# A change to a kernel

A Trainium2 kernel in Tile. Each change is traced through the code before it is run; then its result is given, and at the end why.

## The inputs

From the reference program:

~~~python
D_MODEL = 1024
BATCH = 1
SEQ = 512
DEPTH = 2
CHUNK = 64
N_BRANCH = 4
BRANCH_WIDTH = D_MODEL // N_BRANCH
RET_HEADS = 4
RET_DV = BRANCH_WIDTH // RET_HEADS
RET_DK = RET_DV // 2
ATT_HEADS = 4
ATT_DH = BRANCH_WIDTH // ATT_HEADS
ATT_LEFT_CHUNKS = 8
ATT_MAX_REL = 128
GLA_HEADS = 4
GLA_DV = BRANCH_WIDTH // GLA_HEADS
GLA_DK = GLA_DV // 2
GLA_GATE_RANK = 16
GLA_GATE_TAU = 16.0
S5_GROUP = 16
S5_GROUPS = BRANCH_WIDTH // S5_GROUP
S5_STATE = 64
D_FF = ((8 * D_MODEL // 3 + 255) // 256) * 256
DEEPNORM_ALPHA = (2.0 * DEPTH) ** 0.25
DEEPNORM_BETA = (8.0 * DEPTH) ** -0.25
LN_EPS = 1e-5
IN_SIZES = (
    RET_HEADS * RET_DK, RET_HEADS * RET_DK, RET_HEADS * RET_DV, RET_HEADS * RET_DV,
    ATT_HEADS * ATT_DH, ATT_HEADS * ATT_DH, ATT_HEADS * ATT_DH,
    GLA_HEADS * GLA_DK, GLA_HEADS * GLA_DK, GLA_HEADS * GLA_DV, GLA_HEADS * GLA_DV,
    GLA_GATE_RANK,
    BRANCH_WIDTH,
)
IN_WIDTH = sum(IN_SIZES)
~~~

The reference program's inputs, by name, type and shape:

~~~text
x: float32 [1, 512, 1024]
w_in: float32 [2, 1024, 2576]
gla_w_a: float32 [2, 16, 128]
gla_b_a: float32 [2, 128]
att_rel_bias: float32 [2, 4, 257]
s5_lambda_re: float32 [2, 16, 64]
s5_lambda_im: float32 [2, 16, 64]
s5_log_dt: float32 [2, 16]
s5_b_re: float32 [2, 16, 64, 16]
s5_b_im: float32 [2, 16, 64, 16]
s5_c_re: float32 [2, 16, 16, 64]
s5_c_im: float32 [2, 16, 16, 64]
s5_d: float32 [2, 256]
s5_w_glu: float32 [2, 256, 256]
s5_b_glu: float32 [2, 256]
w_gate: float32 [2, 4, 1024, 1024]
b_gate: float32 [2, 4, 1024]
w_branch: float32 [2, 4, 256, 1024]
w_out: float32 [2, 1024, 1024]
ln1_g: float32 [2, 1024]
ln1_b: float32 [2, 1024]
w_ffn_gate: float32 [2, 1024, 2816]
w_ffn_up: float32 [2, 1024, 2816]
w_ffn_down: float32 [2, 2816, 1024]
ln2_g: float32 [2, 1024]
ln2_b: float32 [2, 1024]
~~~

## The kernel

This version passes the check below.

~~~python
import math
from contextlib import ExitStack
import numpy as np
import concourse.bass as bass
import concourse.tile as tile
from concourse import mybir
from concourse._compat import with_exitstack
F32 = mybir.dt.float32
F32R = mybir.dt.float32r
AF = mybir.ActivationFunctionType
ALU = mybir.AluOpType
AX = mybir.AxisListType
P = 128
S = 512
D = 1024
L = 2
NB = 4
CH = 64
NF = 22
DFF = NF * P
ALPHA = (2.0 * L) ** 0.25
EPS = 1e-5
TWO_PI = 2.0 * math.pi
MAGIC = 12582912.0
C_ID, C_PERM, C_M, C_MASK, C_IND, C_HALF = 0, 128, 256, 384, 640, 642
C_N = 644
S_BG, S_D, S_BGLU, S_LR, S_LI, S_LDT, S_FAR = 0, 32, 34, 36, 44, 52, 60
S_LN = 64
S_N = 96
BUFS = {"a": 49, "sg": 6, "acc": 8}
PARAM = dict(LAG=2, AHEAD=4, N1=6, N2=9, N3=9, G1=4, G2=8, G3=8, G4=8)
def bc(ap, shape):
    return ap.broadcast_to(shape)
@with_exitstack
def trunk_kernel(ctx: ExitStack, tc: tile.TileContext, xn, xt, wt, w2, wbr, wo, wgu, wdn,
                 cst, rot, dtab, par, nbias, wa, sb, sc, wglu, lng, lnb, out):
    LAG, AHEAD, N1, N2, N3, G1, G2, G3, G4 = (
        PARAM[k] for k in ("LAG", "AHEAD", "N1", "N2", "N3", "G1", "G2", "G3", "G4"))
    nc = tc.nc
    V, G, A, T, SP = nc.vector, nc.gpsimd, nc.scalar, nc.tensor, nc.sync
    def pool(name, bufs, **kw):
        return ctx.enter_context(tc.tile_pool(name=name, bufs=bufs, **kw))
    cp = pool("cp", 1)
    wp = pool("wp", 3)
    sm = pool("sm", 2)
    ap_ = pool("ap", 49)
    psm = pool("psm", 3, space=bass.MemoryType.PSUM)
    psx = pool("psx", 5, space=bass.MemoryType.PSUM)
    dr = pool("dr", 1, space=bass.MemoryType.DRAM)
    uid = [0]
    def nm(s):
        uid[0] += 1
        return f"{s}{uid[0]}"
    def slot(s, dt=F32, tag="a"):
        n = nm(s)
        return ap_.tile([P, 512], dt, tag=tag, name=n, bufs=BUFS[tag])
    def mm_ps(s):
        n = nm(s)
        return psm.tile([P, 512], F32, tag="mm", name=n)
    def mx_ps(s):
        n = nm(s)
        return psx.tile([P, 512], F32, tag="mx", name=n)
    def split(h, l, src):
        A.copy(h, src)
        V.tensor_tensor(l, src, h.bitcast(F32), ALU.subtract)
    def split_slots(s, src, tags=("a", "a")):
        h, l = slot(s + "h", F32R, tags[0]), slot(s + "l", F32R, tags[1])
        split(h, l, src)
        return h, l
    def three(pairs):
        (ah, al), (bh, bl) = pairs
        return ((ah, bh), (ah, bl), (al, bh))
    XH = cp.tile([P, 8, S], F32R, name="XH")
    XL = cp.tile([P, 8, S], F32R, name="XL")
    def load_x(k):
        r = slot("xr")
        SP.dma_start(r, xt[:, k, :])
        split(XH[:, k, :], XL[:, k, :], r)
    ct = cp.tile([P, C_N], F32, name="ct")
    pt = cp.tile([P, L, S_N], F32, name="pt")
    ident = ct[:, C_ID:C_ID + P]
    perm = ct[:, C_PERM:C_PERM + P]
    mlat = ct[:, C_M:C_M + P]
    mask = ct[:, C_MASK:C_MASK + 256]
    ind = ct[:, C_IND:C_IND + 2]
    mhalf = ct[:, C_HALF:C_HALF + 1]
    hb = cp.tile([P, L, 36], F32, name="hb")
    NJ = 8 * L
    mag = cp.tile([P, NJ], F32, name="mag")
    cfr = cp.tile([P, NJ], F32, name="cfr")
    cfi = cp.tile([P, NJ], F32, name="cfi")
    EAr = cp.tile([P, NJ, 16], F32, name="EAr")
    EAi = cp.tile([P, NJ, 16], F32, name="EAi")
    EBr = cp.tile([P, NJ, 32], F32, name="EBr")
    EBi = cp.tile([P, NJ, 32], F32, name="EBi")
    def s5_constants():
        SP.dma_start(ct, cst)
        SP.dma_start(pt, par)
        G.tensor_scalar(hb, pt[:, :, 0:36], 0.5, None, ALU.mult)
        def tt(o, a, b, op):
            V.tensor_tensor(o, a, b, op)
        def t16(s):
            n = nm(s)
            return cp.tile([P, NJ], F32, name=n)
        lr, li, dt = t16("lr"), t16("li"), t16("dt")
        for l in range(L):
            o = slice(8 * l, 8 * l + 8)
            V.tensor_copy(lr[:, o], pt[:, l, S_LR:S_LR + 8])
            V.tensor_copy(li[:, o], pt[:, l, S_LI:S_LI + 8])
            A.activation(dt[:, o], pt[:, l, S_LDT:S_LDT + 8], AF.Exp)
        ld, th = t16("ld"), t16("th")
        tt(ld, lr, dt, ALU.mult)
        tt(th, li, dt, ALU.mult)
        A.activation(mag, ld, AF.Exp)
        n9 = 9 * NJ
        w = [slot("s5w") for _ in range(3)]
        thk, kf, kh, sn, t1, pr, pi = (w[i // 3][:, n9 * (i % 3):n9 * (i % 3) + n9] for i in range(7))
        for k in range(9):
            V.tensor_scalar(thk[:, NJ * k:NJ * k + NJ], th, float(2 ** k), None, ALU.mult)
        V.tensor_scalar(kf, thk, 1.0 / TWO_PI, None, ALU.mult)
        V.tensor_scalar(kf, kf, MAGIC, None, ALU.add)
        V.tensor_scalar(kf, kf, -MAGIC, None, ALU.add)
        V.tensor_scalar(kh, kf, MAGIC * 4096.0, None, ALU.add)
        V.tensor_scalar(kh, kh, -MAGIC * 4096.0, None, ALU.add)
        tt(kf, kf, kh, ALU.subtract)
        c1 = 6.28125
        c2 = float(np.float32(np.round((TWO_PI - c1) * 2 ** 21) / 2 ** 21))
        c3 = float(np.float32(TWO_PI - c1 - c2))
        for c in (c1, c2, c3):
            for kk in (kh, kf):
                V.scalar_tensor_tensor(thk, kk, -c, thk, ALU.mult, ALU.add)
        V.tensor_scalar(thk, thk, 3.1415925, -3.1415925, ALU.min, ALU.max)
        A.activation(pi, thk, AF.Sin)
        A.activation(sn, thk, AF.Sin, scale=0.5)
        tt(t1, sn, sn, ALU.mult)
        V.tensor_scalar(pr, t1, -2.0, 1.0, ALU.mult, ALU.add)
        nr, ni, den = t16("nr"), t16("ni"), t16("den")
        a1 = t1[:, 0:NJ]
        tt(nr, mag, pr[:, 0:NJ], ALU.mult)
        V.tensor_scalar(nr, nr, -1.0, None, ALU.add)
        tt(ni, mag, pi[:, 0:NJ], ALU.mult)
        tt(den, lr, lr, ALU.mult)
        tt(a1, li, li, ALU.mult)
        tt(den, den, a1, ALU.add)
        V.reciprocal(den, den)
        tt(cfr, nr, lr, ALU.mult)
        tt(a1, ni, li, ALU.mult)
        tt(cfr, cfr, a1, ALU.add)
        tt(cfr, cfr, den, ALU.mult)
        tt(cfi, ni, lr, ALU.mult)
        tt(a1, nr, li, ALU.mult)
        tt(cfi, cfi, a1, ALU.subtract)
        tt(cfi, cfi, den, ALU.mult)
        u = slot("s5u")
        for (er, ei, k0, lv) in ((EBr, EBi, 0, 5), (EAr, EAi, 5, 4)):
            G.memset(er[:, :, 0:1], 1.0)
            G.memset(ei[:, :, 0:1], 0.0)
            for k in range(lv):
                n = 2 ** k
                sh = [P, NJ, n]
                c = bc(pr[:, NJ * (k0 + k):NJ * (k0 + k + 1)].unsqueeze(2), sh)
                s = bc(pi[:, NJ * (k0 + k):NJ * (k0 + k + 1)].unsqueeze(2), sh)
                uu = u[:, 0:NJ * n].rearrange("p (j n) -> p j n", n=n)
                G.tensor_tensor(uu, ei[:, :, 0:n], s, ALU.mult)
                G.tensor_tensor(er[:, :, n:2 * n], er[:, :, 0:n], c, ALU.mult)
                G.tensor_tensor(er[:, :, n:2 * n], er[:, :, n:2 * n], uu, ALU.subtract)
                G.tensor_tensor(uu, ei[:, :, 0:n], c, ALU.mult)
                G.tensor_tensor(ei[:, :, n:2 * n], er[:, :, 0:n], s, ALU.mult)
                G.tensor_tensor(ei[:, :, n:2 * n], ei[:, :, n:2 * n], uu, ALU.add)
    esp = dr.tile([NJ, 2, P, 512], F32, name="esp")
    def s5_table(jj):
        v3 = lambda a: a.rearrange("p (a b) -> p a b", b=32)
        s3 = [P, 16, 32]
        er, ei, tm, tn = slot("er"), slot("ei"), slot("et"), slot("et")
        ar, ai = (bc(x[:, jj, :].unsqueeze(2), s3) for x in (EAr, EAi))
        br_, bi_ = (bc(x[:, jj:jj + 1, :], s3) for x in (EBr, EBi))
        G.tensor_tensor(v3(er), ar, br_, ALU.mult)
        G.tensor_tensor(v3(tm), ai, bi_, ALU.mult)
        G.tensor_tensor(er, er, tm, ALU.subtract)
        SP.dma_start(esp[jj, 0], er)
        G.tensor_tensor(v3(ei), ar, bi_, ALU.mult)
        G.tensor_tensor(v3(tn), ai, br_, ALU.mult)
        G.tensor_tensor(ei, ei, tn, ALU.add)
        SP.dma_start(esp[jj, 1], ei)
    def wload(src, n=1024):
        r = wp.tile([P, 1024], F32, tag="wr", name=nm("wr"))
        SP.dma_start(r[:, :n], src)
        h = wp.tile([P, 1024], F32R, tag="wh", name=nm("wh"))
        l = wp.tile([P, 1024], F32R, tag="wl", name=nm("wl"))
        with tc.high_priority():
            split(h[:, :n], l[:, :n], r[:, :n])
        return h, l
    def gemm_t(src, s, late=None):
        return gemm_ts([src], s, late)[0]
    def gemm_ts(srcs, s, late=None):
        wl = [wload(x) for x in srcs]
        pss = [mm_ps(s) for _ in srcs]
        for (t0, t1) in (((0, 384), (384, S)) if late else ((0, S),)):
            if t0:
                late()
            for (h, l), ps in zip(wl, pss):
                n = 0
                for w, xx in ((h, XH), (h, XL), (l, XH)):
                    for k in range(8):
                        T.matmul(ps[:, t0:t1], w[:, P * k:P * k + P], xx[:, k, t0:t1],
                                 start=(n == 0), stop=(n == 23))
                        n += 1
        return pss
    def gemm_n(srcs, width, pre=None, late=None):
        pss = [mm_ps("gn") for _ in range(3)] + [mx_ps("gn")]
        ws = []
        def prod(c, t):
            h, l = ws[c]
            for kk in range(2):
                k = 2 * c + kk
                for j, (xx, w) in enumerate(((XH, h), (XL, h), (XH, l))):
                    T.matmul(pss[t][:, :width], xx[:, k, P * t:P * t + P],
                             w[:, kk * width:(kk + 1) * width],
                             start=(k == 0 and j == 0), stop=(k == 7 and j == 2))
        for c in range(4):
            if pre:
                pre(2 * c)
                pre(2 * c + 1)
            ws.append(wload(srcs[c], 2 * width))
            for t in range(3 if late and c < 3 else 4):
                prod(c, t)
            if late and c == 2:
                late()
                for c_ in range(3):
                    prod(c_, 3)
        return pss
    def layer_norm(l, w_, xh, pss, gt, bt, t, last):
        st = sm.tile([P, 2, 6], F32, tag="st", name=nm("st"))
        mv = sm.tile([P, 2], F32, tag="mv", name=nm("mv"))
        ve = sm.tile([P, 1], F32, tag="ve", name=nm("ve"))
        rs = sm.tile([P, 1], F32, tag="rs", name=nm("rs"))
        for h in range(2):
            V.scalar_tensor_tensor(xh[h], xh[h], ALPHA, pss[h], ALU.mult, ALU.add)
            V.bn_stats(st[:, h, :], xh[h])
        V.bn_aggr(mv, st)
        V.tensor_scalar(ve, mv[:, 1:2], EPS, None, ALU.add)
        G.tensor_tensor(rs, ve, mhalf, ALU.pow)
        for h in range(2):
            o = slice(512 * h, 512 * h + 512)
            V.tensor_scalar(xh[h], xh[h], mv[:, 0:1], rs, ALU.subtract, ALU.mult)
            if last:
                V.tensor_tensor(xh[h], xh[h], gt[h], ALU.mult)
                V.tensor_tensor(xh[h], xh[h], bt[h], ALU.add)
                SP.dma_start(out[P * t:P * t + P, o], xh[h])
        def rest():
            tp = [mx_ps("tp") for _ in range(2)]
            xf = [slot("xf") for _ in range(2)]
            for h in range(2):
                for k in range(4):
                    cols = slice(P * k, P * k + P)
                    T.transpose(tp[h][:, cols], xh[h][:, cols], ident)
            for h in range(2):
                for k in range(4):
                    cols = slice(P * k, P * k + P)
                    o = S_LN + 16 * w_ + 4 * h + k
                    g, b = pt[:, l, o:o + 1], pt[:, l, o + 8:o + 9]
                    if h:
                        V.tensor_scalar(xf[h][:, cols], tp[h][:, cols], g, b, ALU.mult, ALU.add)
                    else:
                        A.activation(xf[h][:, cols], tp[h][:, cols], AF.Identity, bias=b, scale=g)
            for h in range(2):
                split(XH[:, 4 * h:4 * h + 4, P * t:P * t + P], XL[:, 4 * h:4 * h + 4, P * t:P * t + P],
                      xf[h].rearrange("p (k c) -> p k c", c=P))
                G.tensor_tensor(xh[h], xh[h], gt[h], ALU.mult)
                G.tensor_tensor(xh[h], xh[h], bt[h], ALU.add)
        return rest
    def proj_ln(l, w_, lh, ll, nk, wsrc, kl, xh, gt, bt, last):
        pss = [[(mm_ps if 2 * t + h < 3 else mx_ps)("pj") for h in range(2)] for t in range(4)]
        ws = {}
        def prod(k, t, halves=(0, 1)):
            h_, l_ = ws[k]
            for j, (a, w) in enumerate(((lh[k], h_), (ll[k], h_), (lh[k], l_))):
                for h in halves:
                    T.matmul(pss[t][h], a[:, P * t:P * t + P], w[:, 512 * h:512 * h + 512],
                             start=(k == 0 and j == 0), stop=(k == nk - 1 and j == 2))
        for k in range(nk - kl):
            ws[k] = wload(wsrc[k])
            for t in range(4):
                prod(k, t)
        for k in range(nk - kl, nk):
            ws[k] = wload(wsrc[k])
        rest = None
        for t in range(4):
            for h in range(2):
                for k in range(nk - kl, nk):
                    prod(k, t, (h,))
            if rest and not last:
                rest()
            rest = layer_norm(l, w_, xh[t], pss[t], gt, bt, t, last)
        return rest
    def ln_params(l, which):
        r = []
        for s, src in (("lg", lng), ("lb", lnb)):
            r.append([slot(s), slot(s)])
            for h in range(2):
                SP.dma_start(r[-1][h], bc(src[l, which][None, 512 * h:512 * h + 512], [P, 512]))
        return r
    def silu_of(ps):
        t, s = slot("st"), slot("sg")
        A.activation(t, ps, AF.Tanh, scale=0.5)
        V.scalar_tensor_tensor(s, t, 1.0, ps, ALU.add, ALU.mult)
        return s
    def head_norm(src, o):
        src3, o3, sh = (x.rearrange("p (a e) -> p a e", e=64) if x is not None else [P, 8, 64]
                        for x in (src, o, None))
        m = sm.tile([P, 8], F32, tag="hm", name=nm("hm"))
        v = sm.tile([P, 8], F32, tag="hv", name=nm("hv"))
        r = sm.tile([P, 8], F32, tag="hr", name=nm("hr"))
        q = slot("hq")
        V.tensor_reduce(m, src3, axis=AX.X, op=ALU.add)
        V.scalar_tensor_tensor(o3, bc(m.unsqueeze(2), sh), -1.0 / 64, src3, ALU.mult, ALU.add)
        A.activation(q, o, AF.Square)
        V.tensor_reduce(v, q.rearrange("p (a e) -> p a e", e=64), axis=AX.X, op=ALU.add)
        V.tensor_scalar(v, v, 1.0 / 64, EPS, ALU.mult, ALU.add)
        G.tensor_tensor(r, v, bc(mhalf, [P, 8]), ALU.pow)
        V.tensor_tensor(o3, o3, bc(r.unsqueeze(2), sh), ALU.mult)
        yield
    def attention(l, q, k, v, br):
        far = pt[:, l, S_FAR:S_FAR + 4]
        nbs, brs_, pr = [], [], {}
        for p in range(2):
            nb = slot("nb")
            nbs.append(nb.rearrange("p (e c) -> p e c", e=2))
            SP.dma_start(nbs[p], nbias[l, :, 2 * p:2 * p + 2, :])
            brs_.append((slot("brh", F32R), slot("brl", F32R)))
        yield
        def scores(h, t):
            p, e = h // 2, h % 2
            rw = slice(64 * e, 64 * e + 64)
            w = P * (t + 1)
            ps = mx_ps("as")
            for j, (a, b) in enumerate(three((q[p], k[p]))):
                T.matmul(ps[:, :w], a[rw, P * t:P * t + P], b[rw, 0:w],
                         start=(j == 0), stop=(j == 2))
            x = slot("pp")
            lo = max(0, P * (t - 1))
            V.scalar_tensor_tensor(x[:, lo:w], ps[:, lo:w], 0.125,
                                   nbs[p][:, e, 256 - (w - lo):256], ALU.mult, ALU.add)
            if lo:
                A.activation(x[:, :lo], ps[:, :lo], AF.Identity, bias=far[:, h:h + 1], scale=0.125)
            m = sm.tile([P, 1], F32, tag="am", name=nm("am"), bufs=4)
            s = sm.tile([P, 1], F32, tag="as", name=nm("as"), bufs=4)
            V.tensor_reduce(m, x[:, :w], axis=AX.X, op=ALU.max, negate=True)
            A.activation(x[:, :w], x[:, :w], AF.Exp, bias=m, accum_out=s)
            V.reciprocal(s, s)
            V.tensor_scalar(x[:, :w], x[:, :w], s, None, ALU.mult)
            pr[h, t] = x
        def transposed(h, s_):
            w = S - P * s_
            ps = mx_ps("at")
            for t in range(s_, 4):
                T.transpose(ps[:, P * (t - s_):P * (t - s_) + P],
                            pr[h, t][:, P * s_:P * s_ + P], ident)
            h_, l_ = slot("pth", F32R), slot("ptl", F32R)
            split(h_[:, :w], l_[:, :w], ps[:, :w])
            return h_[:, :w], l_[:, :w]
        for t in range(4):
            scores(0, t)
            yield
        for h in range(4):
            p, e = h // 2, h % 2
            rw = slice(64 * e, 64 * e + 64)
            po, prev = mx_ps("ao"), None
            for s_ in range(5):
                cur = transposed(h, s_) if s_ < 4 else None
                if s_ < 4:
                    yield
                    if h < 3:
                        scores(h + 1, s_)
                        yield
                if prev:
                    for j, (a, b) in enumerate(three((v[s_ - 1], prev))):
                        T.matmul(po[:, P * (s_ - 1):S], a[:, P * p:P * p + P], b,
                                 start=(s_ == 1 and j == 0), stop=(s_ == 4 and j == 2))
                    yield
                prev = cur
            split(brs_[p][0][rw, :], brs_[p][1][rw, :], po[rw, :])
            br[p] = brs_[p]
            yield
    def rotary(ps, ctab, stab):
        f = slot("rf")
        A.copy(f, ps)
        sw = mx_ps("rs")
        T.matmul(sw, perm, f, start=True, stop=True)
        a, b = slot("ra"), slot("rb")
        V.tensor_tensor(b, sw, stab, ALU.mult)
        V.tensor_tensor(a, f, ctab, ALU.mult)
        V.tensor_tensor(a, a, b, ALU.add)
        return split_slots("rq", a)
    def spread(hl, order):
        x = dr.tile([3, P, 512], F32, name=nm("spr"))
        for i in range(3):
            SP.dma_start(x[i], hl[order[i]].bitcast(F32))
        return x
    def stack(x, r0):
        r, y = slot("skr"), slot("stk", F32R)
        SP.dma_start(r[0:96, :], x[:, r0:r0 + 32, :])
        A.copy(y[0:96, :], r[0:96, :])
        return y
    def retention(q, k, v, gate2, br):
        dt = slot("dt")
        SP.dma_start(dt, dtab)
        qs, ks = {}, {}
        for h in range(4):
            qs[h], ks[h] = stack(q, 32 * h), stack(k, 32 * h)
        yield
        def scores(h, s_):
            w = S - P * s_
            ps = mx_ps("rs")
            T.matmul(ps[:, :w], ks[h][0:96, P * s_:P * s_ + P], qs[h][0:96, P * s_:S],
                     start=True, stop=True)
            f = slot("rsf")
            V.tensor_tensor(f[:, 0:P], ps[:, 0:P], dt[:, P * h:P * h + P], ALU.mult)
            sh, sl = slot("rsh", F32R), slot("rsl", F32R)
            split(sh[:, 0:P], sl[:, 0:P], f[:, 0:P])
            if s_ < 3:
                split(sh[:, P:w], sl[:, P:w], ps[:, P:w])
            st[h, s_] = sh[:, :w], sl[:, :w]
        st, todo = {}, [(h, s_) for h in range(4) for s_ in range(4)]
        for _ in range(2):
            scores(*todo.pop(0))
            yield
        for p in range(2):
            ot = slot("ot")
            for e in range(2):
                h = 2 * p + e
                po = mx_ps("ro")
                for s_ in range(4):
                    if todo:
                        scores(*todo.pop(0))
                        yield
                    for j, (a, b) in enumerate(three((v[s_], st.pop((h, s_))))):
                        T.matmul(po[:, P * s_:S], a[:, P * p:P * p + P], b,
                                 start=(s_ == 0 and j == 0), stop=(s_ == 3 and j == 2))
                    yield
                A.copy(ot[64 * e:64 * e + 64, :], po[64 * e:64 * e + 64, :])
                yield
            ps = mx_ps("rn")
            for t in range(4):
                T.transpose(ps[:, P * t:P * t + P], ot[:, P * t:P * t + P], ident)
            o = slot("ro")
            yield from head_norm(ps, o)
            ps = mx_ps("hn")
            for t in range(4):
                T.transpose(ps[:, P * t:P * t + P], o[:, P * t:P * t + P], ident)
            f = slot("hf")
            V.scalar_tensor_tensor(f, ps, 0.5, gate2[p], ALU.mult, ALU.mult)
            br[p] = split_slots("br", f)
            yield
    def gla_in(pss):
        gk, gv = slot("gk"), []
        ga = sm.tile([P, 4, 32], F32, tag="ga", name=nm("ga"))
        G.memset(ga[:, :, 16:32], 1.0)
        for t in range(4):
            A.copy(gk[:, P * t:P * t + P], pss[t][:, 0:P])
            A.copy(ga[:, t, 0:16], pss[t][:, 384:400])
            g = slot("gv", F32R)
            split(g[:, 0:256], g[:, 256:512], pss[t][:, 128:384])
            gv.append(g)
        return gk, ga, gv
    def gla(l, gk, ga, gv, qf, gate2, br):
        wa_t = slot("wa")
        SP.dma_start(wa_t[0:32, 0:P], wa[l])
        yield
        ps = mx_ps("ga")
        for t in range(4):
            T.transpose(ps[0:32, P * t:P * t + P], ga[:, t, :], ident)
        gat = slot("gat")
        A.copy(gat[0:32, :], ps[0:32, :])
        q = []
        for e in range(2):
            h, l_ = slot("qh", F32R), slot("ql", F32R)
            v4 = [a.rearrange("p (t e c) -> p t e c", e=2, c=64) for a in (h, l_, qf)]
            G.memset(v4[0][:, :, 1 - e, :].bitcast(F32), 0.0)
            G.memset(v4[1][:, :, 1 - e, :].bitcast(F32), 0.0)
            split(v4[0][:, :, e, :], v4[1][:, :, e, :], v4[2][:, :, e, :])
            q.append((h, l_))
        yield
        z = mx_ps("gz")
        for t in range(4):
            T.matmul(z[:, P * t:P * t + P], gat[0:32, P * t:P * t + P], wa_t[0:32, 0:P],
                     start=True, stop=True)
        e, la = slot("ge"), slot("la")
        A.activation(e, z, AF.Abs)
        A.activation(e, e, AF.Exp, scale=-1.0)
        A.activation(e, e, AF.Ln, bias=1.0)
        V.scalar_tensor_tensor(la, z, 0.0, e, ALU.min, ALU.subtract)
        yield
        ps = mx_ps("gs")
        T.matmul(ps, mlat, la, start=True, stop=True)
        A.activation(e, ps, AF.Exp)
        V.tensor_tensor(e, e, gk, ALU.mult)
        ps = mx_ps("gl")
        for t in range(4):
            T.matmul(ps[:, 2 * t:2 * t + 2], la[:, P * t:P * t + P], ind, start=True, stop=True)
        gc = sm.tile([P, 8], F32, tag="gc", name=nm("gc"))
        A.activation(gc, ps[:, 0:8], AF.Exp)
        kdh = split_slots("kd", e)
        yield
        o, po, prev, sts = [], None, None, {}
        for t in range(5):
            if t < 4:
                s = slot("gs")
                for e_ in range(2):
                    c = 2 * t + e_
                    rw = slice(64 * e_, 64 * e_ + 64)
                    ps = mx_ps("gu")
                    for j, (a, b0) in enumerate(((kdh[0], 0), (kdh[0], 256), (kdh[1], 0))):
                        T.matmul(ps[:, 0:256], a[rw, P * t:P * t + P], gv[t][rw, b0:b0 + 256],
                                 start=(j == 0), stop=(j == 2))
                    cur = s[:, 256 * e_:256 * e_ + 256]
                    V.tensor_tensor(cur, ps[:, 0:256], mask, ALU.mult)
                    if prev is not None:
                        V.scalar_tensor_tensor(cur, prev, gc[:, c:c + 1], cur, ALU.mult, ALU.add)
                    prev = cur
                sts[t] = split_slots("gs", s)
                yield
            if t > 0:
                u = t - 1
                if u % 2 == 0:
                    po = mx_ps("go")
                n = 0
                for e_ in range(2):
                    cols = slice(256 * e_, 256 * e_ + 256)
                    for a, b in three((q[e_], sts[u])):
                        T.matmul(po[:, 256 * (u % 2):256 * (u % 2) + 256], a[:, P * u:P * u + P],
                                 b[:, cols], start=(n == 0), stop=(n == 5))
                        n += 1
                yield
                if u % 2:
                    f = slot("go")
                    yield from head_norm(po, f)
                    o.append(f)
        for p in range(2):
            ps = mx_ps("hn")
            for t in range(4):
                c = 256 * (t % 2) + P * p
                T.transpose(ps[:, P * t:P * t + P], o[t // 2][:, c:c + P], ident)
            f = slot("hf")
            V.scalar_tensor_tensor(f, ps, 0.5, gate2[p], ALU.mult, ALU.mult)
            br[p] = split_slots("br", f)
            yield
    def s5(l, us, uspr, br):
        bst = []
        for c in range(4):
            r, b = slot("sbr"), slot("sbs", F32R)
            SP.dma_start(r[0:96, :], sb[l, :, 512 * c:512 * c + 512])
            A.copy(b[0:96, :], r[0:96, :])
            V.tensor_tensor(b[64:96, :], r[64:96, :], b[64:96, :].bitcast(F32), ALU.subtract)
            bst.append(b)
        c_f, cc, t_ = slot("scf"), slot("scc"), slot("sct")
        SP.dma_start(c_f, sc[l])
        sh3 = [P, 8, 32]
        cv = lambda a, i: a.rearrange("p (i j c) -> p i j c", i=2, c=32)[:, i]
        fr = bc(cfr[:, 8 * l:8 * l + 8].unsqueeze(2), sh3)
        fi = bc(cfi[:, 8 * l:8 * l + 8].unsqueeze(2), sh3)
        G.tensor_tensor(cv(cc, 0), cv(c_f, 0), fr, ALU.mult)
        G.tensor_tensor(cv(t_, 0), cv(c_f, 1), fi, ALU.mult)
        G.tensor_tensor(cv(cc, 0), cv(cc, 0), cv(t_, 0), ALU.subtract)
        G.tensor_tensor(cv(cc, 1), cv(c_f, 0), fi, ALU.mult)
        G.tensor_tensor(cv(t_, 1), cv(c_f, 1), fr, ALU.mult)
        V.scalar_tensor_tensor(cv(cc, 1), cv(cc, 1), -1.0, cv(t_, 1), ALU.mult, ALU.subtract)
        yield
        yg, tabs, xs, py, ust = [], {}, {}, {}, {}
        def load_table(j):
            ust[j] = stack(uspr[j // 4], 32 * (j % 4))
            tabs[j] = (slot("er"), slot("ei"))
            for x in range(2):
                SP.dma_start(tabs[j][x], esp[8 * l + j, x])
        def inputs(j):
            u0, g0 = 32 * (j % 4), j // 4
            cpd = slot("cpd", F32R)
            G.memset(cpd.bitcast(F32), 0.0)
            cp4 = cpd.rearrange("p (s i c) -> p s i c", s=2, i=2)
            csrc = cc.rearrange("p (i j c) -> p i j c", i=2, c=32)[:, :, j]
            split(cp4[:, 0, :, u0:u0 + 32], cp4[:, 1, :, u0:u0 + 32], csrc)
            vv = []
            u = ust.pop(j)
            for i in range(2):
                ps = mx_ps("sv")
                c0 = 256 * (j % 2) + P * i
                T.matmul(ps, bst[j // 2][0:96, c0:c0 + P], u[0:96, :], start=True, stop=True)
                vv.append(ps)
            er, ei = tabs[j]
            m1, m2, m3, m4 = (slot("sm") for _ in range(4))
            V.tensor_tensor(m1, vv[0], er, ALU.mult)
            V.tensor_tensor(m4, vv[0], ei, ALU.mult)
            V.tensor_tensor(m2, vv[1], ei, ALU.mult)
            V.tensor_tensor(m3, vv[1], er, ALU.mult)
            V.tensor_tensor(m1, m1, m2, ALU.add)
            V.tensor_tensor(m3, m3, m4, ALU.subtract)
            return cp4, m1, m2, m3, m4
        def states(j, cp4, m1, m2, m3, m4):
            er, ei = tabs.pop(j)
            mg = bc(mag[:, 8 * l + j:8 * l + j + 1], [P, 512])
            V.tensor_tensor_scan(m2, mg, m1, 0.0, ALU.mult, ALU.add)
            V.tensor_tensor_scan(m4, mg, m3, 0.0, ALU.mult, ALU.add)
            V.tensor_tensor(m1, er, m2, ALU.mult)
            V.tensor_tensor(m3, ei, m4, ALU.mult)
            V.tensor_tensor(m1, m1, m3, ALU.subtract)
            V.tensor_tensor(m3, er, m4, ALU.mult)
            V.tensor_tensor(er, ei, m2, ALU.mult)
            V.tensor_tensor(m3, m3, er, ALU.add)
            xs[j] = cp4, split_slots("xr", m1), split_slots("xi", m3)
        def outputs(j):
            g0 = j // 4
            if j % 4 == 0:
                py[g0] = mx_ps("sy")
            cp4, xr, xi = xs.pop(j)
            for i, xx in enumerate((xr, xi)):
                for n, (a, b) in enumerate(three(((0, 1), xx))):
                    T.matmul(py[g0], cp4[:, a, i, :], b, start=(j % 4 == 0 and i == 0 and n == 0),
                             stop=(j % 4 == 3 and i == 1 and n == 2))
            if j % 4 == 3:
                y, q, th = slot("sy"), slot("sq"), slot("sth")
                d = pt[:, l, S_D + g0:S_D + g0 + 1]
                for u, z in ((us[g0][1], py[g0]), (us[g0][0], y)):
                    V.scalar_tensor_tensor(y, u.bitcast(F32), d, z, ALU.mult, ALU.add)
                A.activation(q, y, AF.Square)
                V.tensor_scalar(q, q, 0.044715, 1.0, ALU.mult, ALU.add)
                V.tensor_tensor(q, q, y, ALU.mult)
                A.activation(th, q, AF.Tanh, scale=math.sqrt(2.0 / math.pi))
                V.scalar_tensor_tensor(y, th, 1.0, y, ALU.add, ALU.mult)
                yg.append((y, split_slots("yg", y)))
        load_table(0)
        for j in range(8 + LAG):
            if j < 7:
                load_table(j + 1)
            if j < 8:
                m = inputs(j)
                yield
                states(j, *m)
                yield
            if j >= LAG:
                outputs(j - LAG)
                yield
            if j == 7:
                wg = slot("swg")
                SP.dma_start(wg, wglu[l])
            if j == 8:
                wgh = split_slots("swg", wg)
        for p in range(2):
            ps = mx_ps("sg")
            n = 0
            for k in range(2):
                for a, b in three((wgh, yg[k][1])):
                    c0 = 256 * k + P * p
                    T.matmul(ps, a[:, c0:c0 + P], b, start=(n == 0), stop=(n == 5))
                    n += 1
            th, f = slot("sth"), slot("sf")
            A.activation(th, ps, AF.Tanh, bias=hb[:, l, S_BGLU + p:S_BGLU + p + 1], scale=0.25)
            V.scalar_tensor_tensor(th, th, 1.0, yg[p][0], ALU.add, ALU.mult)
            V.tensor_scalar(f, th, 0.25, None, ALU.mult)
            br[p] = split_slots("br", f)
            yield
    def gate_stream(l, order, brs, mix):
        sgs, bws, acc = {}, {}, [None] * 8
        def gate(bi, i):
            pg = gemm_t(wt[l, 13 + 8 * bi + i], "pg")
            sgs[bi, i] = slot("sg", tag="sg")
            A.activation(sgs[bi, i], pg, AF.Tanh, bias=hb[:, l, 8 * bi + i:8 * bi + i + 1], scale=0.5)
        def load(bi, c):
            bws[bi, c] = slot("bwr")
            SP.dma_start(bws[bi, c], wbr[l, bi, c])
        def branch(bi, i, first, last):
            sg = sgs.pop((bi, i))
            pb = mm_ps("pb")
            n = 0
            for k in range(2):
                for a, b in three((bws[bi, i // 2], brs[bi][k])):
                    c0 = 256 * (i % 2) + P * k
                    T.matmul(pb, a[:, c0:c0 + P], b, start=(n == 0), stop=(n == 5))
                    n += 1
            if first:
                acc[i] = slot("acc", tag="acc")
                V.scalar_tensor_tensor(acc[i], sg, 1.0, pb, ALU.add, ALU.mult)
            else:
                V.scalar_tensor_tensor(sg, sg, 1.0, pb, ALU.add, ALU.mult)
                G.tensor_tensor(acc[i], acc[i], sg, ALU.add)
            if last:
                h, l_ = slot("mh", F32R), slot("ml", F32R)
                A.activation(h, acc[i], AF.Copy, scale=0.5)
                V.scalar_tensor_tensor(l_, acc[i], 0.5, h.bitcast(F32), ALU.mult, ALU.subtract)
                mix.append((h, l_))
        todo = [(bi, i) for bi in order for i in range(8)]
        for k in range(len(todo) + AHEAD):
            if k < len(todo):
                gate(*todo[k])
            j = k - AHEAD + 3
            if 0 <= j < len(todo) and j % 2 == 0:
                load(todo[j][0], todo[j][1] // 2)
            j = k - AHEAD + 1
            if 0 <= j < len(todo) and j % 2 == 0:
                c = (todo[j][0], todo[j][1] // 2)
                bws[c] = split_slots("bw", bws[c])
            if k >= AHEAD:
                branch(*todo[k - AHEAD], k - AHEAD < 8, k - AHEAD >= 24)
            yield
    def run(*gens):
        lists = [[g, n, 0, True] for g, n in gens]
        k = 0
        while any(x[3] for x in lists):
            live = [x for x in lists if x[3]]
            x = min(live, key=lambda y: (y[2] + 1) / y[1])
            x[2] += 1
            try:
                next(x[0])
            except StopIteration:
                x[3] = False
            k += 1
    def chain(*gens):
        for g in gens:
            yield from g
    xsp = dr.tile([S, D], F32, name="xsp")
    rest = None
    for l in range(L):
        tt_ = lambda i, s: gemm_t(wt[l, i], s)
        pv = gemm_n(w2[l, 0], 512, load_x if l == 0 else None, rest)
        if l > 0:
            for t in range(4):
                for h in range(2):
                    SP.dma_start(xsp[P * t:P * t + P, 512 * h:512 * h + 512], xh[t][h])
        vr, va = [], []
        for t in range(4):
            for c, v in enumerate((vr, va)):
                x = slot("v", F32R)
                split(x[:, 0:256], x[:, 256:512], pv[t][:, 256 * c:256 * c + 256])
                v.append((x[:, 0:256], x[:, 256:512]))
        su, uspr = [], []
        for i in range(2):
            ps = tt_(11 + i, "su")
            su.append(split_slots("u", ps))
            uspr.append(spread(su[i], (0, 1, 0)))
        if l == 0:
            s5_constants()
        aq = [split_slots("aq", tt_(4 + i, "aq")) for i in range(2)]
        ak = [split_slots("ak", tt_(6 + i, "ak")) for i in range(2)]
        brs = [[None, None] for _ in range(4)]
        mix = []
        rd = {}
        def ret_proj():
            tabs = []
            for i in range(4):
                tabs.append(slot("rot"))
                SP.dma_start(tabs[i], rot[i])
            rd["q"] = spread(rotary(tt_(0, "rq"), *tabs[0:2]), (0, 1, 0))
            yield
            rd["k"] = spread(rotary(tt_(1, "rk"), *tabs[2:4]), (0, 0, 1))
            yield
            rd["g"] = []
            for i in range(2):
                rd["g"].append(silu_of(tt_(2 + i, "rg")))
                yield
        def gla_proj():
            rd["kv"] = gla_in(gemm_n(w2[l, 1], 400))
            yield
            rd["gq"] = slot("gq")
            A.activation(rd["gq"], tt_(8, "gq"), AF.Copy, scale=32.0 ** -0.5)
            yield
            rd["gg"] = []
            for i in range(2):
                rd["gg"].append(silu_of(tt_(9 + i, "gr")))
                yield
        g_s5 = s5(l, su, uspr, brs[3])
        g_gate = gate_stream(l, (1, 0, 2, 3), brs, mix)
        def tables():
            for j in range(8):
                s5_table(j)
                yield
        if l == 0:
            run((tables(), 8))
        run((attention(l, aq, ak, va, brs[1]), 54), (ret_proj(), 4), (_take(g_gate, G1), G1),
            (_take(g_s5, N1), N1))
        run((retention(rd["q"], rd["k"], vr, rd["g"], brs[0]), 43), (_take(g_gate, G2), G2),
            (gla_proj(), 4), (_take(g_s5, N2), N2))
        run((gla(l, *rd["kv"], rd["gq"], rd["gg"], brs[2]), 18), (_take(g_gate, G3), G3),
            (_take(g_s5, N3), N3))
        run((g_s5, 30 - N1 - N2 - N3), (_take(g_gate, G4), G4))
        xh = [[slot("x") for _ in range(2)] for _ in range(4)]
        for t in range(4):
            for h in range(2):
                src = xn if l == 0 else xsp
                SP.dma_start(xh[t][h], src[P * t:P * t + P, 512 * h:512 * h + 512])
        gt, bt = ln_params(l, 0)
        run((g_gate, 8))
        rest = proj_ln(l, 0, [m[0] for m in mix], [m[1] for m in mix], 8, wo[l], 3, xh, gt, bt, False)
        gt, bt = ln_params(l, 1)
        ghs, gls = [], []
        for f in range(NF):
            pg, pu = gemm_ts([wgu[l, 2 * f], wgu[l, 2 * f + 1]], "pg", rest if f == 0 else None)
            s = slot("fs")
            A.activation(s, pg, AF.Silu)
            V.tensor_tensor(s, s, pu, ALU.mult)
            h, l_ = split_slots("g", s, ("acc", "acc") if f < 4 else ("sg", "sg") if f < 7 else ("a", "a"))
            ghs.append(h)
            gls.append(l_)
            if l + 1 < L and f % 2 == 1 and f < 16:
                s5_table(8 * l + 8 + f // 2)
        rest = proj_ln(l, 1, ghs, gls, NF, wdn[l], 3, xh, gt, bt, l == L - 1)
def _take(g, n):
    for _ in range(n):
        try:
            next(g)
        except StopIteration:
            return
        yield
def _tiles(w):
    *b, k, n = w.shape
    w = w.reshape(*b, k // P, P, n // P, P)
    nb = len(b)
    w = np.moveaxis(w, nb + 2, nb)
    w = np.swapaxes(w, nb + 1, nb + 2)
    return np.ascontiguousarray(w.reshape(*b, n // P, P, k))
def _constants():
    f = np.float32
    c = np.zeros((P, C_N), f)
    i = np.arange(P)
    c[:, C_ID:C_ID + P] = np.eye(P, dtype=f)
    d = i % 32
    swap = i - d + (d + 16) % 32
    c[swap, C_PERM + i] = 1.0
    later = (i[:, None] > i[None, :]) & (i[:, None] // CH == i[None, :] // CH)
    c[:, C_M:C_M + P] = later * f(1.0 / 16)
    c[:, C_MASK:C_MASK + 256] = (i[:, None] // 32 == np.arange(256)[None, :] // 64)
    for e in range(2):
        c[:, C_IND + e] = (i // CH == e) * f(1.0 / 16)
    c[:, C_HALF] = -0.5
    inv = f(1.0) / (f(10000.0) ** (np.arange(16, dtype=f) / f(16)))
    ang = np.arange(S, dtype=f)[:, None] * inv[None, :]
    cos, sin = np.cos(ang).T, np.sin(ang).T
    g = np.repeat(1.0 - 2.0 ** (-5.0 - np.arange(4, dtype=np.float64)), 32)[:, None]
    cos = np.tile(np.concatenate([cos, cos]), (4, 1)).astype(np.float64)
    sin = np.tile(np.concatenate([-sin, sin]), (4, 1)).astype(np.float64)
    n = np.arange(S)[None, :]
    rot = np.stack([cos * g ** n, sin * g ** n, cos * g ** -n * 32.0 ** -0.5, sin * g ** -n * 32.0 ** -0.5])
    m, n = np.arange(P)[:, None], np.arange(P)[None, :]
    dtab = [np.where(n < m, h ** (2.0 * (m - n)), 1.0) * (m // CH <= n // CH) for h in g[::32, 0]]
    dtab = np.concatenate(dtab, axis=1)
    return c, rot.astype(f), dtab.astype(f)
def _layout(inp):
    f = np.float32
    a = {k: np.asarray(v) for k, v in inp.items()}
    w = a["w_in"]
    cut = np.cumsum([0, 128, 128, 256, 256, 256, 256, 256, 128, 128, 256, 256, 16, 256])
    rq, rk, rv, rg, aq, ak, av, gq, gk, gv, gr, ga, su = (
        w[:, :, cut[i]:cut[i + 1]] for i in range(13))
    r = {}
    x = a["x"].reshape(S, D)
    r["xn"] = np.ascontiguousarray(x)
    r["xt"] = np.ascontiguousarray(x.T.reshape(8, P, S).transpose(1, 0, 2))
    t_in = _tiles(np.concatenate([rq, rk, rg, aq, ak, gq, gr, su], axis=2))
    gates = _tiles(a["w_gate"]).reshape(L, NB * 8, P, D)
    r["wt"] = np.concatenate([t_in, gates], axis=1)
    two = []
    for cols in ((rv, av), (gk, gv, ga)):
        c = np.concatenate(cols, axis=2)
        n = c.shape[2]
        two.append(np.ascontiguousarray(
            c.reshape(L, 4, 2, P, n).transpose(0, 1, 3, 2, 4).reshape(L, 4, P, 2 * n)))
    r["w2a"], r["w2b"] = two
    wb = _tiles(a["w_branch"])
    r["wbr"] = np.ascontiguousarray(
        wb.reshape(L, NB, 4, 2, P, 256).transpose(0, 1, 2, 4, 3, 5).reshape(L, NB, 4, P, 512))
    r["wo"] = a["w_out"].reshape(L, 8, P, D)
    r["wgu"] = np.stack([_tiles(a["w_ffn_gate"]), _tiles(a["w_ffn_up"])], axis=2).reshape(L, 2 * NF, P, D)
    r["wdn"] = a["w_ffn_down"].reshape(L, NF, P, D)
    r["cst"], r["rot"], r["dtab"] = _constants()
    par = np.zeros((P, L, S_N), f)
    par[:, :, S_BG:S_BG + 32] = a["b_gate"].reshape(L, 32, P).transpose(2, 0, 1)
    par[:, :, S_D:S_D + 2] = a["s5_d"].reshape(L, 2, P).transpose(2, 0, 1)
    par[:, :, S_BGLU:S_BGLU + 2] = a["s5_b_glu"].reshape(L, 2, P).transpose(2, 0, 1)
    par[:, :, S_LR:S_LR + 8] = a["s5_lambda_re"].reshape(L, 8, P).transpose(2, 0, 1)
    par[:, :, S_LI:S_LI + 8] = a["s5_lambda_im"].reshape(L, 8, P).transpose(2, 0, 1)
    par[:, :, S_LDT:S_LDT + 8] = np.repeat(a["s5_log_dt"], 64, axis=1).reshape(L, 8, P).transpose(2, 0, 1)
    par[:, :, S_FAR:S_FAR + 4] = a["att_rel_bias"][:, :, 256][None]
    for w in range(2):
        for i, n in enumerate((f"ln{w + 1}_g", f"ln{w + 1}_b")):
            o = S_LN + 16 * w + 8 * i
            par[:, :, o:o + 8] = a[n].reshape(L, 8, P).transpose(2, 0, 1)
    r["par"] = par
    q, kk = np.arange(P)[:, None], np.arange(256)[None, :]
    rel = np.clip(q - (kk - P), -128, 128) + 128
    nb = a["att_rel_bias"][:, :, rel]
    nb[:, :, np.broadcast_to((q < CH) & (kk >= P + CH), (P, 256))] = f(-1e30)
    r["nbias"] = np.ascontiguousarray(nb.transpose(0, 2, 1, 3))
    wa = np.zeros((L, 32, P), f)
    wa[:, :16] = a["gla_w_a"]
    wa[:, 16] = a["gla_b_a"]
    r["wa"] = wa
    sb = np.zeros((L, 3, 2, 16, 8, 2, 2, 64), f)
    sc = np.zeros((L, 2, 64, 2, 8, 2, 16), f)
    for i, (b, c) in enumerate((("s5_b_re", "s5_c_re"), ("s5_b_im", "s5_c_im"))):
        bb = a[b].reshape(L, 8, 2, 64, 16)
        c_ = a[c].reshape(L, 8, 2, 16, 64)
        for e in range(2):
            sb[:, :, e, :, :, i, e, :] = bb[:, :, e].transpose(0, 3, 1, 2)[:, None]
            sc[:, e, :, i, :, e, :] = c_[:, :, e].transpose(0, 3, 1, 2)
    r["sb"] = sb.reshape(L, 96, 2048)
    r["sc"] = sc.reshape(L, P, 512)
    r["wglu"] = np.ascontiguousarray(
        a["s5_w_glu"].reshape(L, 2, P, 256).transpose(0, 2, 1, 3).reshape(L, P, 512))
    r["lng"] = np.stack([a["ln1_g"], a["ln2_g"]], axis=1)
    r["lnb"] = np.stack([a["ln1_b"], a["ln2_b"]], axis=1)
    return r
def _emit(tc, t):
    a = dict(t)
    l2 = [[t["w2a"][l], t["w2b"][l]] for l in range(L)]
    class _W2:
        def __getitem__(self, i):
            return l2[i[0]][i[1]]
    a.pop("w2a")
    a.pop("w2b")
    trunk_kernel(tc, w2=_W2(), **a)
def kernel(**inputs):
    import concourse.bacc as _bacc
    from concourse.bass_utils import run_bass_kernel_spmd as _run
    nc = _bacc.Bacc("TRN2", target_bir_lowering=False, num_devices=1)
    arrays, args = {}, {}
    for name, v in _layout(inputs).items():
        arrays["in_" + name] = v
        args[name] = nc.dram_tensor("in_" + name, v.shape, mybir.dt.from_np(v.dtype),
                                    kind="ExternalInput").ap()
    args["out"] = nc.dram_tensor("out_0_dram", (S, D), F32, kind="ExternalOutput").ap()
    with tile.TileContext(nc) as tc:
        _emit(tc, args)
    r = _run(nc, [arrays], core_ids=[0])
    return r.results[0]["out_0_dram"].reshape(1, S, D)
~~~

## The check

Each version is built for the chip and then run in the instruction-level simulator with its race detector on. The run must end, and the outputs must be finite and agree with the reference within bounds. A version can fail by a data race, a semaphore race, a deadlock, NaN or inf, wrong values, a read of memory that it has not written, or a refusal by the build. The simulator fills memory that was never written with NaN and refuses most reads of bytes that still belong to an earlier tile. Tile gives a tile its slot at its first write; tiles of one tag take their slots in the order in which the code first writes them, while other ready work may be reordered; a deadlock over slots is found when the kernel is built.

## Change 1, to the kernel above

~~~diff
--- before.py
+++ after.py
@@ -567,7 +567,12 @@
         V.scalar_tensor_tensor(cv(cc, 1), cv(cc, 1), -1.0, cv(t_, 1), ALU.mult, ALU.subtract)
         yield
         yg, tabs, xs, py, ust = [], {}, {}, {}, {}
+        if l == 0:
+            s5_table(0)
+            s5_table(1)
         def load_table(j):
+            if l == 0 and j + 2 < 8:
+                s5_table(j + 2)
             ust[j] = stack(uspr[j // 4], 32 * (j % 4))
             tabs[j] = (slot("er"), slot("ei"))
             for x in range(2):
@@ -768,12 +773,6 @@
                 yield
         g_s5 = s5(l, su, uspr, brs[3])
         g_gate = gate_stream(l, (1, 0, 2, 3), brs, mix)
-        def tables():
-            for j in range(8):
-                s5_table(j)
-                yield
-        if l == 0:
-            run((tables(), 8))
         run((attention(l, aq, ak, va, brs[1]), 54), (ret_proj(), 4), (_take(g_gate, G1), G1),
             (_take(g_s5, N1), N1))
         run((retention(rd["q"], rd["k"], vr, rd["g"], brs[0]), 43), (_take(g_gate, G2), G2),
~~~

### Trace

1. The diff, in order.
   - Hunk 1a, in `s5`: for `l == 0`, `s5_table(0)` and `s5_table(1)` are called after the first `yield`. This touches tag "a" and DRAM tile `esp[0]`, `esp[1]`.
   - Hunk 1b, in `load_table(j)`: for `l == 0 and j + 2 < 8`, `s5_table(j + 2)` is called ahead of `stack`. Same tag, `esp[2..7]`.
   - Hunk 2: the generator `tables()` and `run((tables(), 8))` are removed before attention.
   - No PSUM bank, shape, `bufs` value or hand-written semaphore changes.

2. Is every `esp` row written before it is read in layer 0? The reader is `SP.dma_start(tabs[j][x], esp[8 * l + j, x])`.
   - Startup writes rows 0 and 1. `load_table(0)` writes row 2, then reads row 0.
   - Trip j=0 calls `load_table(1)`, which writes row 3 and reads row 1.
   - Middle trip j=3 calls `load_table(4)`, which writes row 6 and reads row 4, written in `load_table(2)`.
   - Trip j=4 calls `load_table(5)`, which writes row 7. `load_table(6)` has 8 < 8 false and reads row 6. `load_table(7)` reads row 7.
   - Each row has both halves written by `SP.dma_start(esp[jj, 0], er)` and `esp[jj, 1]`. No row is read early.

3. Layer 1 reads rows 8..15. Does anything removed feed them? `s5_table(8 * l + 8 + f // 2)` in the layer 0 feed-forward loop, with odd f from 1 to 15, gives 8..15. The new calls are guarded by `l == 0`. Untouched.

4. Are the table's own inputs ready? `EAr`, `EAi`, `EBr`, `EBi` live in `cp` with one buffer each and are filled in `s5_constants()`, called in layer 0 before `g_s5` is even created. They are not rewritten. The generator body starts only inside the first `run`, later still. Closed.

5. Is the DRAM round trip ordered? Row 2 is written in `load_table(0)` and read in `load_table(2)`, much nearer than before. The Trainium skill's DMA page says the same queue does not order a dependent DMA; the completion semaphore must be waited on. `esp` is a tile of pool `dr`, so its write and read carry a tracked dependency and the semaphore wait is generated. The distance therefore affects time only. Writes of row j+2 and reads of row j are disjoint, and no row is written twice.

6. Can tag "a", 49 slots, now deadlock? Count `s5_table` by liveness in code order.
   - `er` is first written, then `tm`: 2 live. After the subtract and the DMA of `er`, both have had their last access.
   - `ei`, then `tn`: again 2 live. After the second DMA nothing remains.
   - The rest of `load_table` takes `skr` and `stk`, drops `skr` after `A.copy(y[0:96, :], r[0:96, :])`, then takes `er` and `ei`: 3 live at the end.
   
   With B tiles live at entry, the insertion peaks at B+2, while the old code already reaches B+3 before any outside release. The two startup calls directly precede `load_table(0)`, so they also peak at B+2 against its B+3.

7. Does a table slot depend on work issued later? The readers of the four slots are G arithmetic and the two SP stores, all written before `stack`. `er` needs only constants; its store needs only the subtract. By data, none waits on `uspr`, attention, or another generator. An `ei` waiting for the slot of `er` waits on a store already in the code. No cycle arises. "sg" and "acc" are not used here, since `slot` defaults to "a".

8. Do the new neighbours on G cause a hazard? Before the tables stand `G.tensor_tensor(cv(cc, 1), ...)` and other `cc` work; after them, `G.memset(cpd.bitcast(F32), 0.0)`. They use separate tiles. Inside the table, `er` is rewritten in place over the same partitions, and Tile tracks it. All operands are SBUF fp32, so GpSimd's ban on PSUM is respected. The port shared with VectorE blocks; it does not corrupt.

9. Names and steps. `s5_table` and `esp` are in the enclosing function and `l` is a parameter of `s5`. The table's local `er`, `ei` do not reach `tabs`. No `yield` is added to `s5`, so N1=6, N2=9, N3=9 and the remaining 6 advance it as before. With N1=6, step 2 performs startup and `load_table(1)`, and step 6 reaches `load_table(3)`.

10. Does removing `tables()` remove a needed wait? It only called `s5_table` for j 0..7 and left no tile for others. Its DRAM output is replaced row for row, with the same formula and so the same values.

11. Weighing: the riskiest new access is the read of `esp[2]` soon after its store, closed by the tracked dependency on the `dr` tile. Slot pressure, next in risk, is bounded by B+2 against B+3. No fault is found, so the forecast is that the version passes.

Verdict before the run: it passes the check (chance of passing: 92 in 100).

### Result

The version passed the check.

## Why change 1 passed

A near version produced NaN or inf:

~~~text
NonfiniteError: esp_87 has 65536 nan elements, 100%
~~~

From that version to this one:

~~~diff
--- before.py
+++ after.py
@@ -568,5 +568,10 @@
         yield
         yg, tabs, xs, py, ust = [], {}, {}, {}, {}
+        if l == 0:
+            s5_table(0)
+            s5_table(1)
         def load_table(j):
+            if l == 0 and j + 2 < 8:
+                s5_table(j + 2)
             ust[j] = stack(uspr[j // 4], 32 * (j % 4))
             tabs[j] = (slot("er"), slot("ei"))
@@ -769,11 +774,5 @@
         g_s5 = s5(l, su, uspr, brs[3])
         g_gate = gate_stream(l, (1, 0, 2, 3), brs, mix)
-        def tables():
-            for j in range(8):
-                s5_table(j)
-                yield
-        next(g_s5)
-        tab = [(tables(), 8)] if l == 0 else []
-        run(*tab, (attention(l, aq, ak, va, brs[1]), 54), (ret_proj(), 4), (_take(g_gate, G1), G1),
+        run((attention(l, aq, ak, va, brs[1]), 54), (ret_proj(), 4), (_take(g_gate, G1), G1),
             (_take(g_s5, N1), N1))
         run((retention(rd["q"], rd["k"], vr, rd["g"], brs[0]), 43), (_take(g_gate, G2), G2),
~~~

The easiest break was a read of an `esp` row placed in code before its write. Tile's dependencies follow code order, so a read placed first has no earlier write to wait for.

The near version did this. `next(g_s5)` had already consumed the first `yield`. `run` picks the smallest `(y[2] + 1) / y[1]`: the tables stood at 1/8, then 2/8, and the `_take(g_s5, N1)` entry with N1=6 at 1/6. So `s5_table(0)` was written, then one `s5` step ran `load_table(0)` and `load_table(1)`, and only afterwards did `s5_table(1)` come. The load of `esp[1]` preceded its store. The message `esp_87 has 65536 nan elements, 100%` fits: 128 × 512 = 65536 is one half-row, wholly unwritten. It names no row, so `esp[1]` is likely, derived from the run order.

Here `s5_table(0)` and `s5_table(1)` stand before the loads, and `s5_table(j + 2)` opens `load_table(j)`. Row j is therefore always stored earlier in the same generator, whatever `run` interleaves. The rule about code order comes from the code and Tile's tracking. The Trainium skill's DMA page adds that a shared queue does not order the store and the load, so the tracked dependency must supply the wait.

The trace in hindsight. The forecast was right. Step 2 decided it: rows 0 to 2 before the read of row 0, row 3 with the read of row 1, row 7 in `load_table(5)`, none left for 6 and 7. Recounts agree: `s5` step 2 reaches `load_table(1)` and step 6 reaches `load_table(3)`; the table adds 2 live slots against 3 in the old `load_table`; odd f from 1 to 15 gives rows 8 to 15. Step 11 names `esp[2]`, yet rows 0 and 1 are stored and loaded in one generator step, and row 1 is the likely row of the near version. The pass settles, for build and simulator, the slot question of steps 6 and 7 and the ordering of step 5; nothing on a chip was run.

To carry over. When the producer of a DRAM scratch tile is moved among interleaved generators, list the code order of each row's store and load, including prefetches such as `load_table(j + 1)`. Tile orders a load after a store only if the store is written first.
